# A change to a kernel

A Trainium2 kernel in raw Bass. Each change is traced through the code before it is run; then its result is given, and at the end why.

## The inputs

From the reference program:

~~~python
D_MODEL = 1024
BATCH = 1
SEQ = 256
DEPTH = 2
GRID_W = 64
CTX_LEN = 256
EPS = 1e-6
ROPE_BASE = 10000.0
QBLOCK = 128
N_MOD = 6
MLA_HEADS = 4
MLA_Q_RANK = 256
MLA_KV_RANK = 128
MLA_NOPE = 64
MLA_ROPE = 32
MLA_V = 64
MLA_SCALE = (MLA_NOPE + MLA_ROPE) ** -0.5
SWA_HEADS = 4
SWA_KV_HEADS = 2
SWA_HEAD_DIM = 64
SWA_WINDOW = 128
SWA_SCALE = SWA_HEAD_DIM ** -0.5
DIFF_HEADS = 4
DIFF_QK = 32
DIFF_V = 64
DIFF_SCALE = DIFF_QK ** -0.5
POOL_WINDOWS = (2, 4, 8, 16)
POOL_GROUP = 64
MIX_A = MLA_HEADS * MLA_V
MIX_B = SWA_HEADS * SWA_HEAD_DIM
MIX_C = DIFF_HEADS * DIFF_V
MIX_D = len(POOL_WINDOWS) * POOL_GROUP
D_MIX = MIX_A + MIX_B + MIX_C + MIX_D
IN_SIZES = (MLA_Q_RANK, MLA_KV_RANK, MLA_ROPE,
            SWA_HEADS * SWA_HEAD_DIM, SWA_KV_HEADS * SWA_HEAD_DIM, SWA_KV_HEADS * SWA_HEAD_DIM,
            2 * DIFF_HEADS * DIFF_QK, 2 * DIFF_HEADS * DIFF_QK, DIFF_HEADS * DIFF_V,
            MIX_D)
D_IN = sum(IN_SIZES)
N_EXPERT_GROUPS = 4
D_EXPERT = 512
def setup_inputs(seed: int = 0) -> dict:
    key = jax.random.key(seed)
    ks = jax.random.split(key, 24)
    f32 = jnp.float32
    def nrm(k, shape, scale):
        return jax.random.normal(k, shape, f32) * scale
    return {
        "x": nrm(ks[0], (BATCH, SEQ, D_MODEL), 1.0),
        "c": nrm(ks[1], (BATCH, D_MODEL), 1.0),
        "ctx": nrm(ks[2], (BATCH, CTX_LEN, D_MODEL), 1.0),
        "c_ctx": nrm(ks[3], (D_MODEL,), 1.0),
        "ada_w": nrm(ks[4], (DEPTH, D_MODEL, N_MOD * D_MODEL), 0.5 * D_MODEL ** -0.5),
        "ada_b": nrm(ks[5], (DEPTH, N_MOD * D_MODEL), 0.02),
        "norm_g": 1.0 + nrm(ks[6], (DEPTH, 4, D_MODEL), 0.05),
        "w_in": nrm(ks[7], (DEPTH, D_MODEL, D_IN), D_MODEL ** -0.5),
        "mla_q_gain": 1.0 + nrm(ks[8], (DEPTH, MLA_Q_RANK), 0.05),
        "mla_kv_gain": 1.0 + nrm(ks[9], (DEPTH, MLA_KV_RANK), 0.05),
        "mla_w_uq": nrm(ks[10], (DEPTH, MLA_Q_RANK, MLA_HEADS * (MLA_NOPE + MLA_ROPE)), MLA_Q_RANK ** -0.5),
        "mla_w_ukv": nrm(ks[11], (DEPTH, MLA_KV_RANK, MLA_HEADS * (MLA_NOPE + MLA_V)), MLA_KV_RANK ** -0.5),
        "swa_sink": nrm(ks[12], (DEPTH, SWA_HEADS), 0.5),
        "diff_lambda": nrm(ks[13], (DEPTH, 4, DIFF_QK), 0.1),
        "diff_subln": 1.0 + nrm(ks[14], (DEPTH, DIFF_V), 0.05),
        "pool_w": nrm(ks[15], (DEPTH, len(POOL_WINDOWS), POOL_GROUP, POOL_GROUP), POOL_GROUP ** -0.5),
        "pool_scale": 1.0 + nrm(ks[16], (DEPTH, MIX_D), 0.1),
        "w_out": nrm(ks[17], (DEPTH, D_MIX, D_MODEL), D_MIX ** -0.5),
        "router_gw": nrm(ks[18], (DEPTH, D_MODEL, N_EXPERT_GROUPS), D_MODEL ** -0.5),
        "router_gb": nrm(ks[19], (DEPTH, N_EXPERT_GROUPS), 0.01),
        "router_ew": nrm(ks[20], (DEPTH, D_MODEL, N_EXPERTS), D_MODEL ** -0.5),
        "router_eb": nrm(ks[21], (DEPTH, N_EXPERTS), 0.01),
        "exp_w_gu": nrm(ks[22], (DEPTH, N_EXPERTS, D_MODEL, 2 * D_EXPERT), D_MODEL ** -0.5),
        "exp_w_down": nrm(ks[23], (DEPTH, N_EXPERTS, D_EXPERT, D_MODEL), D_EXPERT ** -0.5),
    }
def setup_inputs(seed=0):
    import zlib
    import numpy as np
    out = dict(_drawn_inputs(seed))
    spreads = {}
    factors = {'mla_kv_gain': 8.0,
     'swa_sink': 64.0,
     'router_gb': 3.499,
     'diff_subln': 5.161,
     'router_eb': 5.585}
    for name, (base, spread) in spreads.items():
        noise = np.random.default_rng([zlib.crc32(name.encode()), seed]).standard_normal(out[name].shape)
        drawn = base * np.exp(spread * noise) if base else spread * noise
        out[name] = jnp.asarray(drawn.astype(out[name].dtype))
    for name, factor in factors.items():
        out[name] = (out[name] * factor).astype(out[name].dtype)
    return out
~~~

## The kernel

This version passes the check below. Parts that the changes do not touch are left out, as marked.

~~~python
import concourse.bass as bass
from concourse import mybir
from contextlib import ExitStack
import numpy as np
F32 = mybir.dt.float32
BF16 = mybir.dt.bfloat16
I32 = mybir.dt.int32
ALU = mybir.AluOpType
ACT = mybir.ActivationFunctionType
AX = mybir.AxisListType
ds = bass.ds
P = 128
D = 1024
KD = D // P
SEQ = 256
NTOK = 512
# ... lines 17 to 19 left out
HEADS = 4
# ... lines 21 to 27 left out
N_EXP, N_GRP, PER_GRP, F_EXP = 16, 4, 4, 512
BLK = 32
MORE = NTOK // BLK - 1
QUADS = P // BLK
MAXBLK = (2 * NTOK + N_EXP * (BLK - 1)) // BLK
COLS = MAXBLK + 3
LAM_INIT = [0.8 - 0.6 * float(np.exp(-0.3 * L)) for L in range(DEPTH)]
# ... lines 35 to 40 left out
def constants():
    cols, parts = 0, []
    def put(name, a):
        nonlocal cols
        full = np.zeros((P, a.shape[1]), np.float32)
        full[:a.shape[0]] = a
        CST[name] = (cols, cols + a.shape[1])
        cols += a.shape[1]
        parts.append(full)
# ... lines 50 to 86 left out
    put("earlier", np.tile((np.arange(4)[None, :] < np.arange(4)[:, None]).reshape(1, 16), (P, 1)))
    for layer, tiles in ((0, 4), (1, 2)):
        put(f"within{layer}", np.tile(np.arange(16 * tiles) % tiles > 0, (P, 1)))
    put("count", np.tile(np.arange(64), (P, 1)))
    put("quad", np.arange(P)[:, None] // BLK)
# ... lines 92 to 97 stand in the diff
    return np.concatenate(parts, 1)
CONSTANTS = constants()
class Marks:
    def __init__(self, nc, ctx, known):
        self.nc, self.ctx, self.known = nc, ctx, known
        self.sems, self.count, self.where, self.bank_of = {}, {}, {}, {}
    def sem(self, name):
        if name not in self.sems:
            self.sems[name] = self.ctx.enter_context(self.nc.semaphore(name))
        return self.sems[name]
    def mark(self, family, *keys, by=1):
        self.count[family] = self.count.get(family, 0) + by
        for key in keys:
            assert key not in self.where, key
            self.where[key] = (family, self.count[family])
        return self.sem(family), by
    def name(self, family, key):
        self.where[key] = (family, self.count[family])
    def at(self, *key):
        if self.known is None:
            return self.sem("unknown"), 1
        family, n = self.known.where[key]
        return self.sem(family), n
    def bank(self, *job):
        return (self.known or self).bank_of.get(job, 0)
def hybrid_block(nc, A, out, known=None):
    ctx = ExitStack()
    with ctx:
        M = Marks(nc, ctx, known)
        mark, at, sem = M.mark, M.at, M.sem
        def sb(name, shape, dt=F32):
            return ctx.enter_context(nc.sbuf_tensor(name, shape, dt))
# ... lines 130 to 134 left out
        ROW_GATE1, ROW_AMP2, ROW_GATE3, ROW_SHIFT2 = range(4)
        EXP_W = 12 * D
        W = [sb(f"weights{i}", [P, EXP_W]) for i in range(2)]
        stage = [W[i // 3][:, i % 3 * 4 * D:(i % 3 + 1) * 4 * D] for i in range(6)]
        x_tok = sb("x_tok", [P, 4, D])
# ... lines 140 to 144 left out
        def part(region, lo, n, s=None, **kw):
            a = region[:, lo:lo + n]
            return a.rearrange(s, **kw) if s else a
        PIECES = ("lo", "hi", "dn")
        pieces = [{name: part(W[i], n * 4 * D, 4 * D) for n, name in enumerate(PIECES)} for i in range(2)]
        pieces.append({"lo": hT[:, :, :].rearrange("p k t -> p (k t)"), "hi": R1[:, :], "dn": spare_w[:, :]})
        w_gu = [[w[name].rearrange("p (k c b j r) -> p k j c b r", k=4, c=2, b=4, j=QUADS) for name in PIECES[0:2]] for w in pieces]
        w_dn = [w["dn"].rearrange("p (k n) -> p k n", k=4) for w in pieces]
# ... lines 153 to 182 left out
        h_scaled = [part(R1, i * D, D) for i in range(2)]
        amp2_row, gate1_row = part(R1, 2 * D, D), part(R1, 3 * D, D)
        gate3_row = [part(W[0], s * D, D) for s in range(2)]
        ya = [part(R1 if i < 2 else spare_w, i % 2 * 2 * D, D) for i in range(4)]
        yb = [part(R1 if i < 2 else spare_w, (i % 2 * 2 + 1) * D, D) for i in range(4)]
        lat = sb("lat", [P, 4 * NTOK])
# ... lines 189 to 191 left out
        y_sb = [part(lat, i * 256, 256) for i in range(2)]
        silu_g, act_rows = (part(lat, 512 + i * P, P) for i in range(2))
        actT = part(lat, 768, P, "p (b s) -> p b s", b=4)
        xg = [part(lat, 896 + i * 256, 256) for i in range(2)]
        xgT = part(lat, 896 + 2 * 256, KD * BLK, "p (k s) -> p k s", k=KD)
# ... lines 197 to 205 left out
        shift2_row = part(spare_w, o, 2 * NTOK)
# ... lines 207 to 209 left out
        ones = sb("ones", [P, P])
        band = sb("band", [P, 2 * SEQ], BF16)
        ident16 = sb("ident16", [P, P], BF16)
        w_uq = sb("w_uq", [P, 2, 384])
# ... lines 214 to 237 left out
        st = sb("st", [P, 8, 8])
# ... lines 239 to 243 left out
        prefix = sb("prefix", [P, 64])
# ... lines 245 to 247 left out
        rs = sb("rs", [P, 40, 4])
# ... lines 249 to 252 left out
        spos_f = sb("spos_f", [P, 2, 8])
        chosen = sb("chosen", [P, 64])
        over, tied = (part(lat, i * 320, 320) for i in range(2))
        at_most, pos_of = part(lat, 640, 64), part(lat, 704, 2 * 64, "p (w c) -> p w c", w=2)
# ... lines 257 to 268 stand in the diff
        ident = C("ident")
        inv_count = C("inv_count").rearrange("p (j t) -> p j t", j=2)
# ... lines 271 to 282 left out
        def uses(place):
            return len(range(place, N_EXP, 3))
# ... lines 285 to 304 left out
        for L in range(DEPTH):
# ... lines 306 to 346 left out
        block = ctx.enter_context(nc.Block())
        @block.tensor
        def _(pe):
# ... lines 350 to 356 left out
            def take(*job, banks=RING):
                bank = min(banks, key=lambda x: taken.get(x, -1))
                reuse(bank, ("read",) + job)
                M.bank_of[job] = bank
                return psum[:, bank, :]
# ... lines 362 to 421 left out
                            tile(name, w, take(name, L), 0, SEQ).then_inc(*mark(S, ("filled", name, L)))
# ... lines 423 to 580 left out
                        nc.tensor.transpose(t[0:64, 0:P], row_src[:, :], ident).then_inc(*mark(S, ("filled", "rowT", L)))
# ... lines 582 to 665 left out
            def route(L):
# ... lines 667 to 670 left out
                nc.tensor.matmul(t[:, 0:n], C("before"), chosen[:, 0:n], start=True, stop=False)
# ... lines 672 to 680 left out
                mm.then_inc(*mark(S, ("filled", "s0", L)))
                pe.wait_ge(*at("slot_hot", L))
                t = take("st", L)
                for i in range(2 * nt):
                    for a in range(QUADS):
# ... lines 686 to 691 stand in the diff
                gu_ps, y_ps = psum[:, 1, :], psum[:, 3, :]
                x_ready, act_ready, actT_ready = sem(f"x_ready{L}"), sem(f"act_ready{L}"), sem(f"actT_ready{L}")
                gu_done, y_done, y_copied = sem(f"gu_done{L}"), sem(f"y_done{L}"), sem(f"y_copied{L}")
                def gate_up(g, place, landed=None):
                    pe.wait_ge(act_ready, g + 1)
                    pe.sem_inc(sem("pe_hold"), 1)
                    pe.wait_ge(x_ready, g + 1)
                    for k in range(KD):
                        w = w_gu[place][k // 4]
                        if landed is not None and k % 4 == 0:
                            pe.wait_ge(sem(f"w_{('lo', 'hi')[k // 4]}{place}"), landed)
                            pe.sem_inc(sem("pe_hold"), 1)
                        for j in range(QUADS):
                            mm = nc.tensor.matmul(gu_ps[BLK * j:BLK * j + BLK, 0:256], xgT[:, k, :], w[:, k % 4, j, :, :, :],
                                                  start=(k == 0), stop=(k == KD - 1), skip_group_check=True)
                        if k == KD // 2 - 1:
                            mm.then_inc(sem(f"lo_done{L}"), 1)
                    mm.then_inc(gu_done, 1)
                def down(g, place):
                    pe.wait_ge(y_copied, g + 1)
                    pe.sem_inc(sem("pe_hold"), 1)
                    pe.wait_ge(actT_ready, g + 1)
                    for b in range(4):
                        for j in range(QUADS):
                            mm = nc.tensor.matmul(y_ps[BLK * j:BLK * j + BLK, 0:256], actT[:, b, :], w_dn[place][:, b, j * 256:(j + 1) * 256],
                                                  start=(b == 0), stop=(b == 3), skip_group_check=True)
                    mm.then_inc(y_done, 1)
                pe.wait_ge(*at("tab", L))
                def expert(triple, place, first=False):
                    before = L * uses(place)
                    n_blocks = pe.value_load(tabs[L][0:1, ds(triple * 3 + (T_NB + place), 1)], min_val=1, max_val=MORE + 1)
                    start = pe.value_load(tabs[L][0:1, ds(triple * 3 + (T_START + place), 1)], min_val=0, max_val=MAXBLK)
                    landed = (triple + (before + 1)) * 16
                    gate_up(start, place, landed)
                    if not first:
                        down(start - 1, (place + 2) % 3)
                    pe.wait_ge(sem(f"w_dn{place}"), landed)
                    pe.sem_inc(sem("pe_hold"), 1)
                    with pe.If(n_blocks > 1):
                        with pe.Fori(start + 1, start + n_blocks) as g:
                            gate_up(g, place)
                            down(g - 1, place)
# ... lines 734 to 773 left out
            pe.wait_ge(*at("ones"))
            for L in range(DEPTH):
                if L:
                    pe.wait_ge(*at("banks_out", L - 1))
                    turn_combined("pe_comb", L, 0)
                project(L)
# ... lines 780 to 787 stand in the diff
                for at_col, lo, hi in ((0, 0, MLA_NOPE), (2 * P, MLA_NOPE, MLA_QK)):
                    dst = w_uq[:, j, at_col:at_col + HEADS * (hi - lo)].rearrange("p (h c) -> p h c", h=HEADS)
                    eng.dma_start(dst, src[:, :, lo:hi]).then_inc(*mark(S, by=16))
# ... lines 791 to 798 left out
        def read(eng, *job):
            eng.wait_ge(*at("filled", *job))
            return psum[:, M.bank(*job), :]
        @block.scalar
        def _(act):
# ... lines 804 to 856 left out
                    act.wait_ge(*at("h_tile", 0, 3))
# ... lines 858 to 863 left out
                    keys = [("read", "kr", L), ("tile", L, "kr")] if g == 3 else []
# ... lines 865 to 876 left out
                        .then_inc(*mark(S, ("read", f"bq{j}", L), ("tile", L, f"bq{j}")))
# ... lines 878 to 907 left out
                a(qr[:, 0:SEQ], src[:, 0:SEQ], ACT.Copy, scale=MLA_SCALE).then_inc(*mark(S, ("read", "qr", L), ("tile", L, "qr")))
# ... lines 909 to 1010 left out
            def route(L):
                S, nt = f"act_route{L}", tiles(L)
                act.wait_ge(*at("g_shift", L))
                a(r4[:, 1, 0:nt, :], r4[:, 0, 0:nt, :], ACT.Exp).then_inc(*mark(S, ("g_exp", L)))
                act.wait_ge(*at("top_diff", L))
                a(rs[:, 7, 0:nt], rs[:, 6, 0:nt], ACT.Exp).then_inc(*mark(S, ("top_exp", L)))
            def experts(L):
                gu_done, silu_ready = sem(f"gu_done{L}"), sem(f"silu_ready{L}")
                y_done, y_copied = sem(f"y_done{L}"), sem(f"y_copied{L}")
                def silu(g):
                    act.wait_ge(gu_done, g + 1)
                    a(silu_g, psum[:, 1, 0:P], ACT.Silu).then_inc(silu_ready, 1)
                def y_out(n, par):
                    act.wait_ge(y_done, n)
                    act.wait_ge(sem(f"y_stored{par}{L}"), ((n + 1) >> 1) * (16 * QUADS))
                    a(y_sb[par], psum[:, 3, 0:256], ACT.Copy).then_inc(y_copied, 1)
                    act.wait_ge(y_copied, n + 1)
                    for j in range(QUADS):
                        act.dma_start(y_rows[ds(n * BLK - BLK, BLK), j * 256:(j + 1) * 256], y_sb[par][BLK * j:BLK * j + BLK, :])\
                            .then_inc(sem(f"y_stored{par}{L}"), 16)
# ... lines 1031 to 1035 left out
                total = act.value_load(tabs[L][0:1, T_TOTAL:T_TOTAL + 1], min_val=N_EXP, max_val=MAXBLK)
# ... lines 1037 to 1039 left out
                with act.Fori(1, (total + 1) >> 1) as pair:
                    for par in range(2):
                        g = pair * 2 + par
                        silu(g)
                        y_out(g, 1 - par)
# ... lines 1045 to 1055 stand in the diff
                    a(rs[:, 22, tt:tt + 1], rs[:, 21, tt:tt + 1], ACT.Exp, scale=-0.5).then_inc(*mark(S, ("y_rstd", L, tt)))
                for s in range(nt // 2):
# ... lines 1058 to 1104 left out
            for L in range(DEPTH):
# ... lines 1106 to 1111 left out
                    a(dlp[:, :, :, 0:1].rearrange("p a b c -> p (a b c)"), dls[:, :], ACT.Exp).then_inc(*mark("act_lam", ("lam_exp",)))
                mix(L)
# ... lines 1114 to 1120 stand in the diff
        def _(v):
            tt_, ts, stt = nc.vector.tensor_tensor, nc.vector.tensor_scalar, nc.vector.scalar_tensor_tensor
# ... lines 1123 to 1288 left out
            def diff_norm(L, q):
# ... lines 1290 to 1294 left out
                tt_(o_, o_, subln[:, L, :].unsqueeze(1).to_broadcast([P, HEADS, 64]), ALU.mult).then_inc(*mark(S, ("om", L, "diff", q)))
            def add_out(L):
                S, n = f"v_out{L}", tiles(L)
                def update(tt):
                    v.wait_ge(*at("gate1_row", L, tt // 2))
# ... lines 1300 to 1305 stand in the diff
                        stt(t, read(v, "ot", L, tt, half), rs[:, 17, tt:tt + 1], gate1_row[:, c], ALU.mult, ALU.mult)\
                            .then_inc(*mark(S, ("read", "ot", L, tt, half)))
                        v.wait_ge(*at("read", "ot", L, tt, half))
                        tt_(x_tok[:, tt, c], x_tok[:, tt, c], t, ALU.add).then_inc(*mark(S, ("x", L, 1, tt, half)))
                def evict(tt):
                    src = read(v, "xt", L, tt, 1).rearrange("p (k t) -> p k t", k=4)
                    nc.vector.tensor_copy(hT[:, 4:8, tt * P:(tt + 1) * P], src).then_inc(*mark(S, ("read", "xt", L, tt, 1), ("xT", L, tt, 1)))
                def scale(tt):
# ... lines 1314 to 1320 stand in the diff
                    v.wait_ge(*at(("x2", L, tt), "rstd"))
                    dst = lg[:, 0:20 * n].rearrange("p (g t j) -> p g t j", g=5, t=n)[:, :, tt, :]
                    stt(dst, read(v, "lg", L, tt)[:, 0:20].rearrange("p (g j) -> p g j", g=5), rs[:, 36, tt:tt + 1],
# ... lines 1324 to 1334 left out
            def x_turn(L, par):
                nc.vector.transpose(xgT[:, :, :].rearrange("p k s -> p (k s)"), xg[par]).then_inc(sem(f"x_ready{L}"), 1)
            def route(L):
                S, nt = f"v_route{L}", q_tokens(L) // P
                n = [0]
                def step(ins, *keys):
                    n[0] += 1
                    ins.then_inc(*mark(S, ("step", L, n[0]), *keys))
                    v.wait_ge(*at("step", L, n[0]))
# ... lines 1344 to 1357 left out
                step(ts(gpick[:, 0:4 * nt].rearrange("p (g t) -> p t g", t=nt), rank[:, 0:4 * nt].rearrange("p (t g) -> p t g", t=nt), 0.0, None, ALU.is_equal))
                step(tt_(chosen[:, 0:ne].rearrange("p (g j t) -> p g t j", g=4, t=nt), at_most[:, 0:ne].rearrange("p (g t j) -> p g t j", g=4, t=nt),
# ... lines 1360 to 1405 stand in the diff
                step(red(s1(0), g_, AX.X, ALU.max))
                step(tt_(r4[:, 0, 0:nt, :], g_, s1(0).unsqueeze(2).to_broadcast([P, nt, 4]), ALU.subtract), ("g_shift", L))
# ... lines 1408 to 1417 left out
                step(ts(s1(5), s1(7), 1.0, None, ALU.add))
# ... lines 1419 to 1424 stand in the diff
                def block(g, par):
                    v.wait_ge(sem(f"gathered{1 - par}{L}"), ((g + 1) >> 1) * 16 + 16)
                    v.sem_inc(sem("v_hold"), 1)
                    v.wait_ge(gu_done, g + 1)
                    x_turn(L, 1 - par)
                    v.wait_ge(silu_ready, g + 1)
                    tt_(act_rows, silu_g, psum[:, 1, P:2 * P], ALU.mult).then_inc(act_ready, 1)
                    if not isinstance(g, int) or g:
                        v.wait_ge(y_done, g)
                        v.sem_inc(sem("v_hold"), 1)
                    v.wait_ge(act_ready, g + 2)
                    nc.vector.transpose(actT[:, :, :].rearrange("p b s -> p (b s)"), act_rows).then_inc(actT_ready, 1)
                    v.wait_ge(actT_ready, g + 1)
                total = v.value_load(tabs[L][0:1, T_TOTAL:T_TOTAL + 1], min_val=N_EXP, max_val=MAXBLK)
# ... lines 1439 to 1507 left out
            nc.vector.tensor_copy(ada_bT[:, :], t[:, P:P + 96]).then_inc(*mark(S0, ("read", "vec")))
# ... lines 1509 to 1518 left out
            for L in range(DEPTH):
# ... lines 1520 to 1524 left out
                    shared_rows()
# ... lines 1526 to 1533 stand in the diff
            def zero_queries(L):
# ... lines 1535 to 1553 left out
                def step(ins, *keys):
                    n[0] += 1
                    ins.then_inc(*mark(S, ("pstep", L, j, n[0]), *keys))
                    g_.wait_ge(*at("pstep", L, j, n[0]))
# ... lines 1558 to 1585 left out
                    g_.wait_ge(*at("filled", "lg", L - 1, tiles(L - 1) - 1))
# ... lines 1587 to 1593 left out
            def vector_row(L, which, s, dst, key):
                src = vec_out[L].rearrange("(j k) p -> j (k p)", k=KD)[2 * which + s]
                g_.dma_start(dst, src.partition_broadcast(P)).then_inc(*mark(f"dma_{key}{s}", (key, L, s), by=16))
            def route(L):
# ... lines 1598 to 1604 left out
                for tt in range(nt):
                    g_.wait_ge(*at("h_scaled", L, tt))
# ... lines 1607 to 1612 stand in the diff
                    dst = h_out.rearrange("p (a k r) -> p k a r", a=QUADS, k=KD)
                    gt(dst, h_scaled[tt % 2].rearrange("p (k a r) -> p k a r", k=KD, a=QUADS),
                       shift2_row.rearrange("p (k a r) -> p k a r", k=KD, a=QUADS), ALU.add).then_inc(*mark(S, ("h_tile", L, tt)))
                    g_.wait_ge(*at("h_tile", L, tt))
# ... lines 1617 to 1622 stand in the diff
                for tt in range(tiles(L)):
                    g_.wait_ge(*at("h_stored", L, tt))
                g_.wait_ge(*at("slot0", L))
                def gather(g, par, made=False):
                    if made:
                        g_.sem_inc(col_ready, 1)
# ... lines 1629 to 1631 left out
                        g_.sem_inc(sem("hold"), 1)
# ... lines 1633 to 1643 left out
                        g_.sem_inc(sem("hold"), 1)
# ... lines 1645 to 1648 left out
                g_.sem_inc(sem("hold"), 1)
# ... lines 1650 to 1653 left out
                g_.sem_inc(sem("hold"), 1)
# ... lines 1655 to 1671 left out
            for L in range(DEPTH):
                zero_queries(L)
                cosines(L)
                pooling(L, 0)
# ... lines 1676 to 1682 stand in the diff
                it = items[n]
                buf = buffers[n]
                if buf in buffers[:n] and it not in [("in", 1, i) for i in range(3)]:
                    last = max(i for i in range(n) if buffers[i] == buf)
                    sp.wait_ge(*at("used", last))
                dst = staged(it) if it[0] != "ada" else stage[buf].rearrange("p (k c) -> p k c", k=2)
# ... lines 1689 to 1701 left out
            for L in range(DEPTH):
# ... lines 1703 to 1705 left out
                    sp.wait_ge(sem(f"{DONE['lo']}{L - 1}"), cum)
# ... lines 1707 to 1734 left out
                sp.wait_ge(*at("filled", "pool", L, 1))
                load_piece(L, 0, 0, "dn")
                for n in (hi - 2, hi - 1):
                    sp.wait_ge(*at("used", n))
                for piece in (("lo", "dn") if L else ("lo", "hi")):
# ... lines 1740 to 1748 stand in the diff
                def next_expert(triple, place):
                    cum = sp.value_load(tabs[L][0:1, ds(triple * 3 + (T_CUM - 3 + place), 1)], min_val=1, max_val=MAXBLK)
                    for piece, done in DONE.items():
                        sp.wait_ge(sem(f"{done}{L}"), cum)
# ... lines 1753 to 1782 left out
~~~

## The check

Each version is built for the chip and then run in the instruction-level simulator with its race detector on. The run must end, and the outputs must be finite and agree with the reference within bounds. A version can fail by a data race, a semaphore race, a deadlock, NaN or inf, wrong values, a read of memory that it has not written, or a refusal by the build. The simulator fills memory that was never written with NaN and refuses most reads of bytes that still belong to an earlier tile.

## Change 1, to the kernel above

~~~diff
--- before.py
+++ after.py
@@ -92,6 +92,7 @@
     for layer, tiles in ((0, 4), (1, 2)):
         put(f"token{layer}", QUADS * np.tile(np.arange(P)[:, None] + P * np.arange(tiles)[None], (1, 2)))
     put("quarter", np.arange(P)[:, None] // DIFF_QK == np.arange(4)[None])
+    put("tokens", np.tile(QUADS * np.arange(SEQ), (P, 1)))
     put("quarter_scaled", (np.arange(P)[:, None] // DIFF_QK == np.arange(4)[None]) * DIFF_SCALE)
     CST["loaded"] = (0, cols)
     put("zeros", np.zeros((P, D // 2)))
@@ -257,12 +258,21 @@
         place_hot = part(lat, 0, 8 * BLK, "p (i s) -> p i s", i=8)
         hot0 = part(lat, 2 * NTOK, 4 * BLK, "p (t s) -> p t s", t=4)
         block_id = part(lat, 3 * NTOK, 8 * COLS, "p (i b) -> p i b", i=8)
+        h_last = [x_tok[:, 2 + tt, :] for tt in range(2)]
+        place_last, place_token, place_weight, hot_parts = (part(lat, o, 4 * BLK, "p (i s) -> p i s", i=4) for o in (896, 1664, 1792, 1920))
+        block_last = part(lat, 1152, 4 * COLS, "p (i b) -> p i b", i=4)
+        hot = part(lat, 1024, 2 * BLK, "p (t s) -> p t s", t=2)
+        assert 1152 + 4 * COLS <= 896 + 2 * 256
+        uq = w_uq[:, :, :].rearrange("p j n -> p (j n)")
+        hot_weight, slot_now = uq[:, 0:SEQ], uq[:, SEQ:SEQ + 2]
+        slot_table = uq[:, 2 * SEQ:2 * SEQ + 2 * COLS].rearrange("p (b w) -> p b w", w=2)
         slots = sb("slots", [P, COLS], I32)
         slot_col = sb("slot_col", [P, 2], I32)
         tabs = [sb(f"tab{L}", [P, 64], I32) for L in range(DEPTH)]
         T_NB, T_START, T_CUM, T_TOTAL = 0, 16, 32, 48
         psum = ctx.enter_context(nc.psum_tensor("psum", [P, 8, 512], F32))
         RING, B_SUM, B_ADA = range(6), 6, 7
+        B_ROWS, B_GU, B_TABLE, B_Y, B_OUT = 0, 1, 2, 3, range(4, 8)
         def C(name, rows_=P):
             a, b = CST[name]
             return cst[0:rows_, a:b]
@@ -686,6 +696,112 @@
                         mm = nc.tensor.matmul(t[BLK * a:BLK * a + BLK, 0:COLS], place_hot[:, i, :], block_id[:, i, :],
                                               start=(i == 0), stop=(i == 2 * nt - 1), skip_group_check=True)
                 mm.then_inc(*mark(S, ("filled", "st", L)))
+            def select(g):
+                pe.wait_ge(sem("hot_ready"), g + 1)
+                if not isinstance(g, int):
+                    pe.sem_inc(sem("pe_hold"), 1)
+                for tt in range(2):
+                    moving = h_last[tt].rearrange("p (k a r) -> p a k r", k=KD, a=QUADS)
+                    for a in range(QUADS):
+                        mm = nc.tensor.matmul(psum[BLK * a:BLK * a + BLK, B_ROWS, 0:256], hot[:, tt, :], moving[:, a, :, :],
+                                              start=(tt == 0), stop=(tt == 1), skip_group_check=True)
+                mm.then_inc(sem("selected"), 1)
+            def route_last():
+                L, S, nt = 1, "pe_route1", 2
+                pe.wait_ge(*at("hot_zero"))
+                for bank in (B_ROWS, B_GU, B_Y, *B_OUT):
+                    if bank in last_read:
+                        pe.wait_ge(*at(*last_read[bank]))
+                for bank in B_OUT:
+                    nc.tensor.matmul(psum[:, bank, :], hot_weight[:, 0:P], x_tok[:, 0, 0:512], start=True, stop=True, skip_group_check=True)
+                pe.wait_ge(*at("chosen", L))
+                t = take("rk", L, banks=(B_TABLE,))
+                n = 16 * nt
+                nc.tensor.matmul(t[:, 0:n], C("before"), chosen[:, 0:n], start=True, stop=False)
+                nc.tensor.matmul(t[:, 0:n], ones[:, :], prefix[:, 0:n], start=False, stop=True)
+                nc.tensor.matmul(t[:, n:n + 16], ones[:, :], prefix[:, 0:n].rearrange("p (e t) -> p e t", t=nt)[:, :, nt - 1], start=True, stop=True)\
+                    .then_inc(*mark(S, ("filled", "rk", L)))
+                for tt in range(nt):
+                    pe.wait_ge(*at("h_tile", L, tt))
+                select(0)
+            def slot_tables():
+                L, S = 1, "pe_route1"
+                for job, key, places_ in ((("st", L), ("slot_hot", L), place_token), (("wt", L), ("place_weight", L), place_weight)):
+                    pe.wait_ge(*at(*key))
+                    t = take(*job, banks=(B_TABLE,))
+                    for i in range(4):
+                        for a in range(QUADS):
+                            mm = nc.tensor.matmul(t[BLK * a:BLK * a + BLK, 0:COLS], places_[:, i, :], block_last[:, i, :],
+                                                  start=(i == 0), stop=(i == 3), skip_group_check=True)
+                    mm.then_inc(*mark(S, ("filled", *job)))
+            def experts_last():
+                L = 1
+                gu_ps, y_ps = psum[:, B_GU, :], psum[:, B_Y, :]
+                x_ready, act_ready, actT_ready = sem(f"x_ready{L}"), sem(f"act_ready{L}"), sem(f"actT_ready{L}")
+                gu_done, y_done, y_copied = sem(f"gu_done{L}"), sem(f"y_done{L}"), sem(f"y_copied{L}")
+                def gate_up(g, place, landed=None):
+                    pe.wait_ge(act_ready, g + 1)
+                    pe.sem_inc(sem("pe_hold"), 1)
+                    pe.wait_ge(x_ready, g + 1)
+                    for k in range(KD):
+                        w = w_gu[place][k // 4]
+                        if landed is not None and k % 4 == 0:
+                            pe.wait_ge(sem(f"w_{('lo', 'hi')[k // 4]}{place}"), landed)
+                            pe.sem_inc(sem("pe_hold"), 1)
+                        for j in range(QUADS):
+                            mm = nc.tensor.matmul(gu_ps[BLK * j:BLK * j + BLK, 0:256], xgT[:, k, :], w[:, k % 4, j, :, :, :],
+                                                  start=(k == 0), stop=(k == KD - 1), skip_group_check=True)
+                        if k == KD // 2 - 1:
+                            mm.then_inc(sem(f"lo_done{L}"), 1)
+                    mm.then_inc(gu_done, 1)
+                def down(done, place):
+                    pe.wait_ge(y_copied, done)
+                    pe.sem_inc(sem("pe_hold"), 1)
+                    pe.wait_ge(actT_ready, done)
+                    for b in range(4):
+                        for j in range(QUADS):
+                            mm = nc.tensor.matmul(y_ps[BLK * j:BLK * j + BLK, 0:256], actT[:, b, :], w_dn[place][:, b, j * 256:(j + 1) * 256],
+                                                  start=(b == 0), stop=(b == 3), skip_group_check=True)
+                    mm.then_inc(y_done, 1)
+                def add_rows(count):
+                    pe.wait_ge(sem("hot_weighted"), count)
+                    pe.sem_inc(sem("pe_hold"), 1)
+                    pe.wait_ge(y_copied, count)
+                    for tt in range(2):
+                        for j in range(QUADS):
+                            mm = nc.tensor.matmul(psum[:, B_OUT[j], tt * 256:(tt + 1) * 256], hot_weight[BLK * j:BLK * j + BLK, tt * P:(tt + 1) * P],
+                                                  y_sb[0][BLK * j:BLK * j + BLK, :], start=False, stop=True, skip_group_check=True)
+                    mm.then_inc(sem("rows_added"), 1)
+                def block(g, place, place_before, landed=None):
+                    gate_up(g, place, landed)
+                    select(g + 1)
+                    down(g, place_before)
+                    add_rows(g)
+                gate_up(0, 0, (uses(0) + 1) * 16)
+                select(1)
+                slot_tables()
+                pe.wait_ge(*at("tab", L))
+                def expert(triple, place, first=False):
+                    n_blocks = pe.value_load(tabs[L][0:1, ds(triple * 3 + (T_NB + place), 1)], min_val=1, max_val=MORE + 1)
+                    start = pe.value_load(tabs[L][0:1, ds(triple * 3 + (T_START + place), 1)], min_val=0, max_val=MAXBLK)
+                    landed = (triple + (uses(place) + 1)) * 16
+                    if not first:
+                        block(start, place, (place + 2) % 3, landed)
+                    pe.wait_ge(sem(f"w_dn{place}"), landed)
+                    pe.sem_inc(sem("pe_hold"), 1)
+                    with pe.If(n_blocks > 1):
+                        with pe.Fori(start + 1, start + n_blocks) as g:
+                            block(g, place, place)
+                for place in range(3):
+                    expert(0, place, first=(place == 0))
+                with pe.Fori(1, N_EXP // 3) as triple:
+                    for place in range(3):
+                        expert(triple, place)
+                expert(N_EXP // 3, 0)
+                total = pe.value_load(tabs[L][0:1, T_TOTAL:T_TOTAL + 1], min_val=N_EXP, max_val=MAXBLK)
+                down(total, 0)
+                add_rows(total)
+                add_rows(total + 1)
             def experts(L):
                 for bank in (1, 3):
                     pe.wait_ge(*at(*last_read[bank]))
@@ -780,8 +896,12 @@
                 latent_projections(L)
                 mix(L)
                 project_out(L)
-                route(L)
-                experts(L)
+                if L == 0:
+                    route(L)
+                    experts(L)
+                else:
+                    route_last()
+                    experts_last()
         def small_weights(eng, L, S):
             for j in range(2):
                 src = A["mla_w_uq"][L].rearrange("(j p) (h c) -> p j h c", p=P, h=HEADS)[:, j, :, :]
@@ -1045,11 +1165,37 @@
                 with act.If((total & 1) < 1):
                     y_out(total, 1)
                 act.sem_inc(sem("hold_act"), 1)
+            def experts_last():
+                L = 1
+                gu_done, silu_ready = sem(f"gu_done{L}"), sem(f"silu_ready{L}")
+                y_done, y_copied = sem(f"y_done{L}"), sem(f"y_copied{L}")
+                def silu(g):
+                    act.wait_ge(gu_done, g + 1)
+                    a(silu_g, psum[:, B_GU, 0:P], ACT.Silu).then_inc(silu_ready, 1)
+                def y_out(n):
+                    act.wait_ge(y_done, n)
+                    act.wait_ge(sem("rows_added"), n)
+                    a(y_sb[0], psum[:, B_Y, 0:256], ACT.Copy).then_inc(y_copied, 1)
+                act.wait_ge(*at("tab", L))
+                act.sem_inc(y_copied, 1)
+                total = act.value_load(tabs[L][0:1, T_TOTAL:T_TOTAL + 1], min_val=N_EXP, max_val=MAXBLK)
+                silu(0)
+                with act.Fori(1, total) as g:
+                    silu(g)
+                    y_out(g)
+                y_out(total)
+                act.wait_ge(sem("rows_added"), total + 1)
+                act.sem_inc(sem("hold_act"), 1)
             def combine(L):
                 S, nt = f"act_comb{L}", tiles(L)
                 def y_stats(tt):
-                    act.wait_ge(*at("y_sum", L, tt))
-                    a(yb[tt], ya[tt], ACT.Square, accum_out=rs[:, 20, tt:tt + 1]).then_inc(*mark(S, ("y_sq", L, tt)))
+                    if L:
+                        src = psum[:, 4:8, tt * 256:(tt + 1) * 256]
+                        ins = a(yb[tt].rearrange("p (j c) -> p j c", j=4), src, ACT.Square, accum_out=rs[:, 20, tt:tt + 1])
+                    else:
+                        act.wait_ge(*at("y_sum", L, tt))
+                        ins = a(yb[tt], ya[tt], ACT.Square, accum_out=rs[:, 20, tt:tt + 1])
+                    ins.then_inc(*mark(S, ("y_sq", L, tt)))
                     act.wait_ge(*at("y_sq", L, tt))
                     a(rs[:, 21, tt:tt + 1], rs[:, 20, tt:tt + 1], ACT.Ln, scale=1.0 / D, bias=C("eps")).then_inc(*mark(S, ("y_ln", L, tt)))
                     act.wait_ge(*at("y_ln", L, tt))
@@ -1114,7 +1260,10 @@
                 project_out(L)
                 route(L)
                 act.preload_act_table(ACT.Silu)
-                experts(L)
+                if L == 0:
+                    experts(L)
+                else:
+                    experts_last()
                 act.preload_act_table_set(LN_EXP)
                 combine(L)
         @block.vector
@@ -1300,6 +1449,9 @@
                     v.wait_ge(*at(("o", L, tt), "rstd"))
                     if tt >= 2:
                         v.wait_ge(*at("h_tile", L, tt - 2))
+                    if L and tt == 0:
+                        v.wait_ge(*at("filled", "qn", L, 1))
+                        nc.vector.memset(hot_weight, 0.0).then_inc(*mark(S, ("hot_zero",)))
                     for half in range(2):
                         c = slice(half * 512, half * 512 + 512)
                         t = h_scaled[tt % 2][:, c]
@@ -1314,7 +1466,7 @@
                     v.wait_ge(*at("amp2_row", L, tt // 2))
                     v.wait_ge(*at(("x2", L, tt), "rstd"))
                     v.wait_ge(*at("x", L, 1, tt, 1))
-                    stt(h_scaled[tt % 2], x_tok[:, tt, :], rs[:, 36, tt:tt + 1], amp2_row, ALU.mult, ALU.mult)\
+                    stt(h_last[tt] if L else h_scaled[tt % 2], x_tok[:, tt, :], rs[:, 36, tt:tt + 1], amp2_row, ALU.mult, ALU.mult)\
                         .then_inc(*mark(S, ("h_scaled", L, tt)))
                 def logits(tt):
                     v.wait_ge(*at("read", "rt_c", L))
@@ -1360,46 +1512,61 @@
                          gpick[:, 0:4 * nt].rearrange("p (g t) -> p g t", t=nt).unsqueeze(3).to_broadcast([P, 4, nt, 4]), ALU.mult))
                 step(nc.vector.tensor_tensor_scan(prefix[:, 0:ne], C(f"within{L}"), chosen[:, 0:ne], 0.0, ALU.mult, ALU.add),
                      ("chosen", L))
-                tt_(rs[:, 38, 0:nt], C(f"token{L}")[:, 0:nt], chosen[:, 0:nt], ALU.mult).then_inc(*mark(S, ("token0", L)))
+                if L == 0:
+                    tt_(rs[:, 38, 0:nt], C(f"token{L}")[:, 0:nt], chosen[:, 0:nt], ALU.mult).then_inc(*mark(S, ("token0", L)))
                 for which in range(2):
                     ts(at_most[:, 0:ne], rank[:, 4 * nt:20 * nt], float(which), None, ALU.is_equal).then_inc(*mark(S, ("ranked", L, which)))
                     v.wait_ge(*at("ranked", L, which))
                     step(tt_(picked[:, which, 0:ne].rearrange("p (t g j) -> p g t j", g=4, t=nt), at_most[:, 0:ne].rearrange("p (g t j) -> p g t j", g=4, t=nt),
                              gpick[:, 0:4 * nt].rearrange("p (g t) -> p g t", t=nt).unsqueeze(3).to_broadcast([P, 4, nt, 4]), ALU.mult))
                 t = read(v, "rk", L)
-                step(tt_(hot0[:, 0:nt, :], t[:, 0:nt].unsqueeze(2).to_broadcast([P, nt, BLK]),
+                first_hot, value = (hot0, rs[:, 38, 0:nt]) if L == 0 else (hot, chosen[:, 0:nt])
+                step(tt_(first_hot[:, 0:nt, :], t[:, 0:nt].unsqueeze(2).to_broadcast([P, nt, BLK]),
                          C("count")[:, 0:BLK].unsqueeze(1).to_broadcast([P, nt, BLK]), ALU.is_equal))
-                v.wait_ge(*at("token0", L))
-                step(tt_(hot0[:, 0:nt, :], hot0[:, 0:nt, :], rs[:, 38, 0:nt].unsqueeze(2).to_broadcast([P, nt, BLK]), ALU.mult), ("hot0", L))
+                if L == 0:
+                    v.wait_ge(*at("token0", L))
+                step(tt_(first_hot[:, 0:nt, :], first_hot[:, 0:nt, :], value.unsqueeze(2).to_broadcast([P, nt, BLK]), ALU.mult), ("hot0", L))
+                if L:
+                    v.sem_inc(sem("hot_ready"), 1)
+                    v.sem_inc(sem(f"act_ready{L}"), 1)
+                    v.sem_inc(sem("hot_weighted"), 1)
                 step(ts(cnt_i[:, 0, :], t[:, ne:ne + 16], float(BLK - 1), None, ALU.add))
                 step(ts(cnt_i[:, 1, :], cnt_i[:, 0, :], -BLK, None, ALU.bitwise_and))
                 step(ts(nb32[:, 1:17], cnt_i[:, 1, :], float(BLK), None, ALU.max))
                 step(nc.vector.tensor_tensor_scan(start32[:, :], ones[:, 0:17], nb32[:, :], 0.0, ALU.mult, ALU.add))
-                first = read(v, "s0", L)
-                ts(slot_col[:, 0:1], first[:, 0:1], C("quad"), None, ALU.add).then_inc(*mark(S, ("read", "s0", L), ("slot0", L)))
+                if L == 0:
+                    first = read(v, "s0", L)
+                    ts(slot_col[:, 0:1], first[:, 0:1], C("quad"), None, ALU.add).then_inc(*mark(S, ("read", "s0", L), ("slot0", L)))
+                else:
+                    rows_turn(1)
                 place = vals[:, 0, 0:ne].rearrange("p (t e) -> p t e", t=nt)
                 step(tt_(place, t[:, 0:ne].rearrange("p (e t) -> p t e", t=nt), start32[:, 0:16].unsqueeze(1).to_broadcast([P, nt, 16]), ALU.add), ("read", "rk", L))
                 step(tt_(pos_of[:, :, 0:ne], picked[:, :, 0:ne], vals[:, 0, 0:ne].unsqueeze(1).to_broadcast([P, 2, ne]), ALU.mult))
                 step(red(rs[:, 11:13, 0:nt], pos_of[:, :, 0:ne].rearrange("p w (t e) -> p w t e", t=nt), AX.X, ALU.add))
                 step(nc.vector.tensor_copy(spos[:, 0:2 * nt].rearrange("p (w t) -> p w t", w=2), rs[:, 11:13, 0:nt]), ("spos", L))
                 n2 = 2 * nt
+                in_block, in_token, blocks = (place_hot, place_hot, block_id) if L == 0 else (place_last, place_token, block_last)
                 ts(spos_t[:, 0, 0:n2], spos[:, 0:n2], BLK - 1, None, ALU.bitwise_and)
                 step(ts(spos_t[:, 1, 0:n2], spos[:, 0:n2], 5, None, ALU.logical_shift_right))
                 step(nc.vector.tensor_copy(spos_f[:, :, 0:n2], spos_t[:, :, 0:n2]))
-                tt_(place_hot[:, 0:n2, :], spos_f[:, 0, 0:n2].unsqueeze(2).to_broadcast([P, n2, BLK]),
+                tt_(in_block[:, 0:n2, :], spos_f[:, 0, 0:n2].unsqueeze(2).to_broadcast([P, n2, BLK]),
                     C("count")[:, 0:BLK].unsqueeze(1).to_broadcast([P, n2, BLK]), ALU.is_equal).then_inc(*mark(S, ("place_hot", L)))
-                tt_(block_id[:, 0:n2, :], spos_f[:, 1, 0:n2].unsqueeze(2).to_broadcast([P, n2, COLS]),
+                tt_(blocks[:, 0:n2, :], spos_f[:, 1, 0:n2].unsqueeze(2).to_broadcast([P, n2, COLS]),
                     C("count")[:, 0:COLS].unsqueeze(1).to_broadcast([P, n2, COLS]), ALU.is_equal).then_inc(*mark(S, ("block_id", L)))
                 v.wait_ge(*at("place_hot", L))
-                tt_(place_hot[:, 0:n2, :], place_hot[:, 0:n2, :], C(f"token{L}").unsqueeze(2).to_broadcast([P, n2, BLK]), ALU.mult)\
+                tt_(in_token[:, 0:n2, :], in_block[:, 0:n2, :], C(f"token{L}").unsqueeze(2).to_broadcast([P, n2, BLK]), ALU.mult)\
                     .then_inc(*mark(S, ("slot_hot", L)))
+                if L:
+                    v.wait_ge(*at("block_id", L))
+                    hot_rows(1)
                 for off, src in ((T_NB, nb32[:, 1:17]), (T_START, start32[:, 0:16]), (T_CUM, start32[:, 1:17]), (T_TOTAL, start32[:, 16:17])):
                     ins = ts(tabs[L][:, off:off + src.shape[1]], src, 1.0 / BLK, None, ALU.mult)
                 step(ins, ("tab", L))
-                t = read(v, "st", L)
-                ts(slots[:, :], t[:, 0:COLS], C("quad"), None, ALU.add).then_inc(*mark(S, ("read", "st", L), ("slots", L)))
-                v.wait_ge(sem(f"gathered0{L}"), 16)
-                x_turn(L, 0)
+                if L == 0:
+                    t = read(v, "st", L)
+                    ts(slots[:, :], t[:, 0:COLS], C("quad"), None, ALU.add).then_inc(*mark(S, ("read", "st", L), ("slots", L)))
+                    v.wait_ge(sem(f"gathered0{L}"), 16)
+                    x_turn(L, 0)
                 def s1(i):
                     return rs[:, i, 0:nt]
                 g_ = lg[:, 0:4 * nt].rearrange("p (t g) -> p t g", t=nt)
@@ -1419,6 +1586,60 @@
                 step(nc.vector.reciprocal(s1(8), s1(5)))
                 step(tt_(s1(9), s1(8), s1(4), ALU.mult))
                 step(tt_(s1(10), s1(9), s1(7), ALU.mult), ("weights", L))
+                if L:
+                    step(tt_(place_weight.rearrange("p (w t) s -> p w t s", w=2), place_last.rearrange("p (w t) s -> p w t s", w=2),
+                             rs[:, 9:11, 0:nt].unsqueeze(3).to_broadcast([P, 2, nt, BLK]), ALU.mult), ("place_weight", L))
+                    for which, job in enumerate(("st", "wt")):
+                        nc.vector.tensor_copy(slot_table[:, :, which], read(v, job, L)[:, 0:COLS]).then_inc(*mark(S, ("read", job, L)))
+            def rows_turn(count):
+                v.wait_ge(sem("selected"), count)
+                if not isinstance(count, int):
+                    v.sem_inc(sem("v_hold"), 1)
+                nc.vector.transpose(xgT[:, :, :].rearrange("p k s -> p (k s)"), psum[:, B_ROWS, 0:256]).then_inc(sem("x_ready1"), 1)
+            def hot_rows(g):
+                in_g = block_last[:, :, ds(g, 1)].to_broadcast([P, 4, BLK])
+                tt_(hot_parts, place_last, in_g, ALU.mult).then_inc(sem("hot_parts"), 1)
+                v.wait_ge(sem("hot_parts"), g)
+                tt_(hot, hot_parts[:, 0:2, :], hot_parts[:, 2:4, :], ALU.add).then_inc(sem("hot_ready"), 1)
+            def experts_last():
+                L = 1
+                gu_done, silu_ready = sem(f"gu_done{L}"), sem(f"silu_ready{L}")
+                act_ready, actT_ready, y_done = sem(f"act_ready{L}"), sem(f"actT_ready{L}"), sem(f"y_done{L}")
+                def weigh_rows(n):
+                    v.wait_ge(sem("rows_added"), n)
+                    v.sem_inc(sem("v_hold"), 1)
+                    nc.vector.tensor_copy(slot_now.unsqueeze(1), slot_table[:, ds(n - 1, 1), :]).then_inc(sem("slot_now"), 1)
+                    v.wait_ge(sem("slot_now"), n)
+                    ts(hot_weight, C("tokens"), slot_now[:, 0:1], slot_now[:, 1:2], ALU.is_equal, ALU.mult).then_inc(sem("hot_weighted"), 1)
+                def block(g):
+                    v.wait_ge(silu_ready, g + 1)
+                    v.sem_inc(sem("v_hold"), 1)
+                    tt_(act_rows, silu_g, psum[:, B_GU, P:2 * P], ALU.mult).then_inc(act_ready, 1)
+                    rows_turn(g + 2)
+                    if not isinstance(g, int):
+                        v.wait_ge(y_done, g)
+                        v.sem_inc(sem("v_hold"), 1)
+                    v.wait_ge(act_ready, g + 2)
+                    nc.vector.transpose(actT[:, :, :].rearrange("p b s -> p (b s)"), act_rows).then_inc(actT_ready, 1)
+                    v.wait_ge(actT_ready, g + 1)
+                    hot_rows(g + 2)
+                total = v.value_load(tabs[L][0:1, T_TOTAL:T_TOTAL + 1], min_val=N_EXP, max_val=MAXBLK)
+                v.wait_ge(*at("read", "wt", L))
+                block(0)
+                with v.Fori(1, total) as g:
+                    block(g)
+                    weigh_rows(g)
+                weigh_rows(total)
+            def combine_last():
+                S, L = "v_comb1", 1
+                v.wait_ge(*at("gate3_row", L, 0))
+                for tt in range(2):
+                    v.wait_ge(*at("y_rstd", L, tt))
+                    dst = ya[tt].rearrange("p (j c) -> p j c", j=4)
+                    stt(dst, psum[:, 4:8, tt * 256:(tt + 1) * 256], rs[:, 22, tt:tt + 1], gate3_row[0].rearrange("p (j c) -> p j c", j=4),
+                        ALU.mult, ALU.mult).then_inc(*mark(S, ("y_norm", L, tt)))
+                    v.wait_ge(*at("y_norm", L, tt))
+                    tt_(ya[tt], ya[tt], x_tok[:, tt, :], ALU.add).then_inc(*mark(S, ("x", L, 2, tt)))
             def experts(L):
                 x_ready, gu_done, silu_ready = sem(f"x_ready{L}"), sem(f"gu_done{L}"), sem(f"silu_ready{L}")
                 act_ready, actT_ready, y_done = sem(f"act_ready{L}"), sem(f"actT_ready{L}"), sem(f"y_done{L}")
@@ -1526,8 +1747,12 @@
                 mix(L)
                 add_out(L)
                 route(L)
-                experts(L)
-                combine(L)
+                if L == 0:
+                    experts(L)
+                    combine(L)
+                else:
+                    experts_last()
+                    combine_last()
         @block.gpsimd
         def _(g_):
             gt = nc.gpsimd.tensor_tensor
@@ -1607,6 +1832,10 @@
                     if tt == 1 and nt > 2:
                         vector_row(L, ROW_GATE1, 1, gate1_row, "gate1_row")
                         vector_row(L, ROW_AMP2, 1, amp2_row, "amp2_row")
+                    if L:
+                        g_.wait_ge(*at("shift2_row", L, 0))
+                        gt(h_last[tt], h_last[tt], shift2_row, ALU.add).then_inc(*mark(S, ("h_tile", L, tt)))
+                        continue
                     if tt:
                         g_.wait_ge(*at("h_stored", L, tt - 1))
                     g_.wait_ge(*at("shift2_row", L, tt // 2))
@@ -1617,6 +1846,13 @@
                     g_.dma_start(h_rows[L][tt * P:(tt + 1) * P, :], h_out).then_inc(*mark(f"dma_h{tt}", ("h_stored", L, tt), by=16))
                     if tt == 1 and nt > 2:
                         vector_row(L, ROW_SHIFT2, 1, shift2_row, "shift2_row")
+            def experts_last():
+                L = 1
+                g_.wait_ge(*at("tab", L))
+                total = g_.value_load(tabs[L][0:1, T_TOTAL:T_TOTAL + 1], min_val=N_EXP, max_val=MAXBLK)
+                g_.wait_ge(sem(f"lo_done{L}"), total)
+                g_.sem_inc(sem("hold"), 1)
+                vector_row(L, ROW_GATE3, 0, gate3_row[0], "gate3_row")
             def experts(L):
                 x_ready, col_ready = sem(f"x_ready{L}"), sem(f"col_ready{L}")
                 h_parts = h_rows[L].rearrange("t (a c) -> (t a) c", a=QUADS)
@@ -1676,7 +1912,10 @@
                 pooling(L, 1)
                 vectors(L)
                 route(L)
-                experts(L)
+                if L == 0:
+                    experts(L)
+                else:
+                    experts_last()
         @block.sync
         def _(sp):
             def load(n):
@@ -1740,9 +1979,10 @@
                     load_piece(L, 1, 1, piece)
                 sp.wait_ge(*at("filled", "lg", L, tiles(L) - 1))
                 for tt in range(tiles(L)):
-                    sp.wait_ge(*at("h_stored", L, tt))
+                    sp.wait_ge(*at("h_tile" if L else "h_stored", L, tt))
                 load_piece(L, 2, 2, "lo")
-                sp.wait_ge(sem(f"gathered0{L}"), 16)
+                if L == 0:
+                    sp.wait_ge(sem(f"gathered0{L}"), 16)
                 load_piece(L, 2, 2, "hi")
                 load_piece(L, 2, 2, "dn")
                 sp.wait_ge(*at("tab", L))
~~~

### Trace

1. Hunks in order.
- Constants: `put("tokens", ...)`, 256 columns before `loaded`.
- Views: `h_last` on `x_tok` tiles 2 and 3. In `lat`: `place_last` 896:1024, `hot` 1024:1088, `block_last` 1152:1352, `place_token` 1664:1792, `place_weight` 1792:1920, `hot_parts` 1920:2048. In `w_uq`: `hot_weight` 0:256, `slot_now` 256:258, `slot_table` 512:612. Banks 0 to 7 are named.
- PE: `select`, `route_last`, `slot_tables`, `experts_last`; semaphores `hot_ready`, `selected`, `hot_weighted`, `rows_added`.
- ACT: `experts_last`, and `y_stats` reading banks 4:8 in layer 1.
- Vector: `memset(hot_weight)`, `scale` into `h_last`, the layer 1 route, `rows_turn`, `hot_rows`, `experts_last`, `combine_last`.
- GpSimd: shift added in place, late `gate3_row` load. Sync: `h_tile` replaces `h_stored`, and `gathered0` is waited for in layer 0 only.

2. Space. MAXBLK = (1024+496)//32 = 47 and COLS = 50. `block_last` takes 200 columns and ends at 1352, below `xgT` at 1408. `slot_table` ends at 612 of 768. The new constant costs 1 KiB per partition. The full SBUF total cannot be formed from the printed lines.

3. Does the `w_uq` reuse lose weights? The memset follows `v.wait_ge(*at("filled", "qn", L, 1))` and touches columns 0:256, the j=0 nope columns. The rope columns at 256 are overwritten only in `weigh_rows`, long after the PE has passed the projections. The qn line itself is left out.

4. May `scale` write `x_tok` tiles 2 and 3? In layer 1 `tiles(1)` is 2, so updates and the final sum use tiles 0 and 1. The context tiles are read while layer 1 is projected. `scale` runs after the vector engine has read later PE products such as "ot", and PE had waited for both tiles' `xs` marks before it made those. GpSimd adds the shift after `h_scaled`, and PE waits for both `h_tile` marks before `select(0)`.

5. Banks 4 to 7 are opened by a product with `start=True` over 512 columns, a zero `hot_weight` times `x_tok[:, 0, 0:512]`. PE has already passed the x transposes that need the updated tile 0, so this read is ordered and finite. All bits are set, so the later `start=False` writes add. The readers of banks 6 and 7 depend on `if bank in last_read`, whose filling is left out.

6. `select` values. `moving[:, a]` is [128, 8, 32]; partition 32a+s, column 32k+r of bank 0 holds token s, feature 128k+32a+r. The 32×32 transpose puts it at partition 32a+r, column 32k+s, which is what `xgT[:, k, :]` needs. `start=(tt == 0)` opens each of the four quadrants once, so no group clears another. The vector engine may read fp32 from PSUM.

7. The first block uses `rank == count` times `chosen[:, 0:2]`, that is expert 0 for the two tiles. `rk` is ordered (e t), so 0:nt is expert 0. Empty slots give a zero row. For later blocks `hot_parts` sums picks i and i+2, tile 0 and tile 1 each paired with itself, since i = 2w+t. Correct.

8. Counts by hand. Initial increments set `hot_ready`=1, `act_ready`=1, `hot_weighted`=1 and `y_copied`=1.
- g=0: `select(0)` gives `selected`=1, `rows_turn(1)` gives `x_ready`=1, `gate_up(0)` gives `gu_done`=1. `hot_rows(1)` gives `hot_ready`=2 and releases `select(1)`.
- Vector `block(0)`: act_ready 2, `rows_turn(2)` on selected 2, actT_ready 1, then `hot_rows(2)`.
- g=1: PE runs `gate_up(1)`, `select(2)`, `down(1)` with y_copied 1, and `add_rows(1)` with a zero weight. `y_sb[0]` is then old `lat` data, finite because layer 1's mix and the route wrote it. ACT `y_out(1)` makes y_copied 2; `weigh_rows(1)` makes hot_weighted 2.
- g=5: `add_rows(5)` adds block 3, which is y_out(4) with slot column 3. They match.

9. Last trips. `block(total-1)` needs `selected` = total+1, and the last `select` is `select(total)`. The tail does `down(total)`, then `add_rows(total)`, then `add_rows(total+1)`. The vector engine supplies hot_weighted total+1 after rows_added total, and ACT supplies y_copied total+1 after the same count. Nothing waits in a circle. `hot_rows(total+1)` reaches column 48 of 50.

10. Overwrites in the loop. `hot` is rewritten only after `rows_turn(g+2)` saw `selected` g+2. Bank 0 is rewritten after `gate_up` saw x_ready g+1. `hot_weight` and `y_sb[0]` are rewritten after `rows_added` n. Bank 3 is guarded by `y_copied`, bank 1 by `act_ready`. `hot_parts` and `slot_now` each have a completion wait before their readers.

11. Row tiles. `add_rows` uses partitions 32j for K and writes bank 4+j, so different row tiles never share a bank. Quadrant j of `y_sb` holds output columns 256j onward, and `psum[:, 4:8, tt*256:...]` reads them in that order.

12. Tables. `take("st")` and `take("wt")` share bank 2. The second waits for `("read","st",1)`, which the vector engine marks after `place_weight`, itself needing ACT's route. PE waits for `place_weight` before filling "wt", so the order closes. Empty slots name token 0, but their weight is 0, so `is_equal` then `mult` gives nothing.

13. Early ACT write: could `silu(0)` hit `tied` or `pos_of`? `act.wait_ge(*at("tab", L))` stands first, after `pos_of` was reduced.

14. Sync. `hi` overwrites R1 with `amp2_row` and scratch; both are finished once `h_tile` 1 is marked. `dn` covers `shift2_row`, whose readers are the same marks. `gate3_row[0]` lies in the lo piece of place 0, and `lo_done` = total shows its last read.

15. Final combine. ACT reads banks 4:8 for tile 0, then marks `y_rstd` 0; the vector engine then reads columns 0:256 while ACT may square columns 256:512 of the same banks. The page "PSUM — Partial Sum Buffer" counts two engines' reads in one bank and quadrant as a collision on silicon. No wait of ACT on the vector engine is printed, and the call order sits in left-out lines. As bytes the reads are disjoint and neither writes, so a detector of unordered accesses flags it only if it also checks read against read.

16. Weighing. The counts, layouts and lifetimes close. Ranked risks: the read-read bank overlap of step 15 (B), then the unseen `last_read` for banks 6 and 7 (B), then space (H). The riskiest new access is `hot_weight` rewritten each block, closed by `v.wait_ge(sem("rows_added"), n)`. The forecast is a pass, with the bank overlap as the main doubt.

Verdict before the run: it passes the check (chance of passing: 66 in 100).

### Result

The version failed with a data race.

~~~text
PsumBankConflict: PSUM bank conflict (core 0): DVE READ(psum) and the earlier Activation READ(psum) both use PSUM bank 4, partitions 0-31, and nothing orders them: the earlier instruction is Activation instruction #806 and engine DVE is only synchronized with Activation instructions through #805.
Prior Instruction I-6407 : ACT Activation out=[dt.float32@R1_set+3072:[[4096, 128], [1, 1024]], dt.float32@rs_set+81:[[160, 128], [1, 1]]] in=[dt.float32@psum_set+2304:[[4096, 128], [512, 4], [1, 256]], 0, 1, 0] func=ActivationFunctionType.Square  update:S[act_comb1]++1
Current Instruction I-8121 : DVE TensorScalarPtr wait:S[act_comb1]>=3 out=[dt.float32@R1_set:[[4096, 128], [1, 1024]]] in=[dt.float32@psum_set+2048:[[4096, 128], [512, 4], [1, 256]], dt.float32@rs_set+88:[[160, 128], [1, 1]], dt.float32@weights0_set:[[12288, 128], [1, 1024]]] op0=AluOpType.mult reverse0=False op1=AluOpType.mult reverse1=False apply_transpose=False is_tensor_scalar_addr=False is_scalar_tensor_tensor=True is_tensor_tensor_scan=False negate_second_output=False  update:S[v_comb1]++1
~~~

## Trying a fix

Step 15 found this. Activation #806 is tile 1's `Square` (`psum_set+2304`); the DVE `stt` for tile 0 (`psum_set+2048`) waits only for `act_comb1` >= 3, tile 0's `y_rstd`. A repair must order all DVE reads of banks 4 to 7 after tile 1's `y_sq`.

~~~diff
--- before.py
+++ after.py
@@ -1633,4 +1633,5 @@
             def combine_last():
                 S, L = "v_comb1", 1
+                v.wait_ge(*at("y_sq", L, 1))
                 v.wait_ge(*at("gate3_row", L, 0))
                 for tt in range(2):
~~~

Both `Square` reads then finish before the first `stt`, and ACT has no later printed read of banks 4 to 7. The message shows tile 1's `Square` unordered against tile 0's `stt`, so waiting for it should close no circle. Later increments of `act_comb1` follow the counted ones in order. No space changes. The remaining doubt is a hidden fault in the left-out output lines or a value error, so a pass is likely. Chance of passing: 83 in 100.

The patched version passed the check.

The run confirms that one wait on `("y_sq", L, 1)` removes the conflict and that the check finds no second fault behind it; no chip run was made. The patch cures the fault. It gives up the overlap of tile 1's `Square` with tile 0's `stt`, which the shared banks forbid. Tile 1's Ln and Exp may still overlap that `stt`, since the loop keeps its own `y_rstd` wait. No part of the change is lost. The try's "must" was too strong: the other order, with tile 1's `Square` waiting for tile 0's `stt` through `("y_norm", 1, 0)`, would also keep the two reads apart.

## Why change 1 failed

The deciding rule, stated in the PSUM page of the Trainium skill and applied by the check, goes by bank and 32-partition quadrant and includes reads against reads. Before the change, the printed ACT line squared `ya[tt]` in SBUF after `y_sum`, so this `Square` touched no bank.

A run on a chip would be harmed when the reads coincide: the page gives `PSUM_COLLISION` and status 1004, and says that colliding readers mostly get wrong data. Not run on a chip.

The trace in hindsight. Step 15 found the exact pair and cited the page, then discounted it with "a detector of unordered accesses flags it only if it also checks read against read". It leaned on disjoint bytes and on the absence of a write, although the rule it had just cited allows neither excuse. Its remark that the call order sits in left-out lines is true, and the message settles what those lines could have hidden: for tile 0, `v.wait_ge(*at("y_rstd", L, tt))` needs only three ACT marks, and nothing orders tile 1's `Square` against the `stt` that follows. Step 16 then ranked this fault first, yet named `hot_weight` as the riskiest new access, where the failing one was the read of banks 4 to 7, and still forecast a pass.

Step 11's claim that different row tiles use different banks holds for `B_OUT[j]`. The second risk of step 16, the readers of banks 6 and 7, is untouched by the repair, and the patched version passed with it.

To carry over. When a change brings a second engine to a PSUM bank, check that waits order every two accesses by different engines to the same bank and 32-partition quadrant, in one order or the other, and not only those to the tile that is needed. Disjoint columns and read-only use do not excuse the overlap.
